# A change to a kernel

A Trainium2 kernel in raw Bass for eight cores. Each change is traced through the code before it is run; then its result is given, and at the end why.

## The inputs

From the reference program:

~~~python
D_MODEL = 1024
BATCH = 1
SEQ = 16384
DEPTH = 1
DEC_BATCH = 128
DEC_SEQ = 1
PAST_LEN = 16384
D_MIX = D_MODEL
D_ATTN = D_MIX // 2
D_POOL = D_MIX - D_ATTN
HEAD_DIM = 64
N_HEADS = D_ATTN // HEAD_DIM
N_KV_HEADS = 2
GROUP = N_HEADS // N_KV_HEADS
D_KV = N_KV_HEADS * HEAD_DIM
WINDOW = 128
BLOCK = 128
POOL_WINDOWS = (2, 4, 8, 16)
N_POOL_GROUPS = len(POOL_WINDOWS)
POOL_GROUP_DIM = D_POOL // N_POOL_GROUPS
POOL_STATE = max(POOL_WINDOWS) - 1
D_IN_PROJ = D_ATTN + 2 * D_KV + D_ATTN + D_POOL + D_POOL
EPS = 1e-6
NEG_INF = -1e30
def setup_inputs(seed: int = 0) -> dict:
    key = jax.random.key(seed)
    ks = jax.random.split(key, 16)
    f32 = jnp.float32
    return {
        "x_prompt": jax.random.normal(ks[0], (BATCH, SEQ, D_MODEL), f32),
        "x_sample": jax.random.normal(ks[1], (DEC_BATCH, DEC_SEQ, D_MODEL), f32),
        "cache_k": jax.random.normal(ks[2], (DEPTH, DEC_BATCH, WINDOW, N_KV_HEADS, HEAD_DIM), f32),
        "cache_v": jax.random.normal(ks[3], (DEPTH, DEC_BATCH, WINDOW, N_KV_HEADS, HEAD_DIM), f32),
        "state_pool": jax.random.normal(ks[4], (DEPTH, DEC_BATCH, POOL_STATE, D_POOL), f32),
        "norm_w": 1.0 + 0.02 * jax.random.normal(ks[5], (DEPTH, D_MODEL), f32),
        "w_in": jax.random.normal(ks[6], (DEPTH, D_MODEL, D_IN_PROJ), f32) * D_MODEL ** -0.5,
        "q_norm_w": 1.0 + 0.02 * jax.random.normal(ks[7], (DEPTH, HEAD_DIM), f32),
        "k_norm_w": 1.0 + 0.02 * jax.random.normal(ks[8], (DEPTH, HEAD_DIM), f32),
        "sinks": 0.5 * jax.random.normal(ks[9], (DEPTH, N_HEADS), f32),
        "w_pool": jax.random.normal(ks[10], (DEPTH, N_POOL_GROUPS, POOL_GROUP_DIM, POOL_GROUP_DIM), f32) * POOL_GROUP_DIM ** -0.5,
        "pool_scale": 1.0 + 0.02 * jax.random.normal(ks[11], (DEPTH, D_POOL), f32),
        "w_out": jax.random.normal(ks[12], (DEPTH, D_MIX, D_MODEL), f32) * D_MIX ** -0.5,
    }
~~~

## The kernel

This version passes the check below. Parts that the changes do not touch are left out, as marked.

~~~python
import numpy as np
from contextlib import ExitStack
import concourse.bass as bass
import concourse.mybir as mybir
from concourse.bass_utils import run_bass_kernel_spmd
F32 = mybir.dt.float32
BF16 = mybir.dt.bfloat16
AF = mybir.ActivationFunctionType
ALU = mybir.AluOpType
AX = mybir.AxisListType
NCORE = 8
DM = 1024
SEQ = 16384
TOK = SEQ // NCORE
TT = 512
NTILE = TOK // TT
NSMP = 128 // NCORE
NCOL = 2304
EPS = 1e-6
POOLW = (2, 4, 8, 16)
C_ID, C_MP, C_MC, C_MF, C_BLK = 0, 128, 256, 384, 512
NCB = 640
NCF = 640
C_QW, C_KW, C_PS, C_SK, C_RC, C_DM, C_EPS, F_ID = 0, 1, 2, 6, 10, 74, 138, 139
NCST = NCF + 267
K, V, U0, Q0, GA0, GP0 = 0, 1, 2, 6, 10, 14
HALO, SMP = "h", "s"
WIDTH = {HALO: 128, SMP: NSMP, 0: TT, 1: TT, 2: TT, 3: TT}
XBLK = ([(HALO, 0, 128)] + [(0, b * 128, 128) for b in range(4)] + [(SMP, 0, NSMP)]
        + [(t, b * 128, 128) for t in range(1, NTILE) for b in range(4)])
XLAST = {HALO: 0, 0: 4, SMP: 5, 1: 9, 2: 13, 3: 17}
XFIRST = {0: 1, 1: 6, 2: 10, 3: 14}
NX = len(XBLK)
NRING = 3
NXB = 4
DENSE = [0, 1, 2]
LAST = NTILE - 1
_CACHE = {}
BEHIND = {
    "PE": {},
    "ACT": {"z": 1.1, "nrm": 0.3, "sc": 0.3, "ssc": 0.6},
    "DVE": {"out": 1.1, "pp": 0.35, "kt": 0.4, "hist": 0.4, "snk": 0.3, "snu": 0.3, "fin_u": 0.3, "ssc": 1.1,
            "sepi": 0.6},
    "POOL": {"eb": 0.5},
    "SP": {"out": 1.6, "snk": 0.9, "snu": 0.9, "fin_u": 0.9},
}
class Line:
    def __init__(self):
        self.marks = []
    def at(self, beat, *step):
        self.marks.append((beat, step))
    def steps(self, engine):
        behind = BEHIND[engine]
        return [step for _, step in sorted(self.marks, key=lambda m: m[0] + behind.get(m[1][0], 0.0))]
def dense(line, beat, src, j):
    line.at(beat, "z", src, j)
    if is_qk(j):
        line.at(beat + 1.5, "nrm", src, j)
        line.at(beat + 2.4, "nq", src, j)
def rows_in(line, n, beat, lag):
    line.at(beat, "xs", n)
    line.at(beat + lag / 3, "xh", n)
    line.at(beat + lag, "xt", n)
    line.at(beat + lag + 0.02, "xe", n)
def startup(line):
    for n in range(6):
        rows_in(line, n, n, 1.0)
    dense(line, 2.2, HALO, K)
    dense(line, 3.2, HALO, V)
    items = [(0, K), (SMP, K), (0, V), (SMP, V)]
    for g in range(4):
        items += [(HALO, U0 + g), (0, U0 + g), (SMP, U0 + g)]
    for c in range(4):
        items += [(0, Q0 + c), (SMP, Q0 + c)]
    for j in range(GA0, GA0 + 8):
        items += [(0, j), (SMP, j)]
    beat = 7.0
    for src, j in items:
        dense(line, beat, src, j)
        if src == 0 and U0 <= j < Q0:
            line.at(beat + 3, "ps", 0, j - U0)
        if src == 0 and Q0 <= j < GA0:
            rows_in(line, XFIRST[1] + j - Q0, beat + 0.1, 2.0)
        if src == 0 and j >= GA0 and j < GP0:
            line.at(beat + 0.2, "pd", 0, j - GA0)
        beat += 1
    return beat
def gates(line, t, base):
    for i, j in enumerate([GP0, GP0 + 1, GP0 + 2, GP0 + 3, GA0, GA0 + 1, GA0 + 2, GA0 + 3]):
        line.at(base + i, "z", t, j)
    for g in range(4):
        line.at(base + 0.1 + 2 * g, "ps", t, g)
        line.at(base + 2.1 + 2 * g, "pd", t, g)
    return base + 8
def attention_block(line, t, b, beat, second, lag):
    line.at(beat, "sc", t, 2 * b)
    line.at(beat + 0.7, "mk", t, 2 * b)
    line.at(beat + second, "sc", t, 2 * b + 1)
    line.at(beat + second + 0.7, "mk", t, 2 * b + 1)
    line.at(beat + lag, "pv", t, 2 * b)
    line.at(beat + lag, "pv", t, 2 * b + 1)
    line.at(beat + lag + 0.5, "ea", t, b)
    line.at(beat + lag + 0.9, "el", t, b)
    line.at(beat + lag + 1.8, "eb", t, b)
def attention(line, t, base):
    nxt, prv = t + 1, t - 1
    outs = [(prv, b, nh) for b in range(4) for nh in range(2)] if prv >= 0 else []
    if t == 0:
        for i, j in enumerate([K, V, Q0, U0, Q0 + 1, U0 + 1, Q0 + 2, U0 + 2, Q0 + 3, U0 + 3]):
            dense(line, base + i, nxt, j)
        for b in range(4):
            attention_block(line, t, b, base + 0.1 + 2.5 * b, 0.9, 2.4)
        span = 11
        line.at(base, "sld")
    elif nxt < NTILE:
        for i in range(4):
            rows_in(line, XFIRST[nxt] + i, base - 0.6 + 0.9 * i, 1.8)
        row = [None] * 4 + [K, V, None, Q0, U0, None, Q0 + 1, U0 + 1, None, Q0 + 2, U0 + 2, None, Q0 + 3, U0 + 3]
        for i, j in enumerate(row):
            if j is None:
                line.at(base + i, "out", *outs.pop(0))
            else:
                dense(line, base + i, nxt, j)
        assert not outs
        for b in range(4):
            attention_block(line, t, b, base + 0.1 + 4 * b, 1.5, 3.3)
        span = 18
    else:
        outs += [(t, b, nh) for b in range(3) for nh in range(2)]
        for i, o in enumerate(outs):
            line.at(base + i + (1.5 if i >= 12 else 0), "out", *o)
        for b in range(4):
            attention_block(line, t, b, base + 0.1 + 3 * b, 1.1, 2.8)
        line.at(base + 17, "out", t, 3, 0)
        line.at(base + 18, "out", t, 3, 1)
        span = 19
    for g in range(4):
        line.at(base + 0.45 + g, "pp", t, g)
    if nxt < NTILE:
        line.at(base + (2.5 if t == 0 else 5.5), "uh", nxt)
    if t == 1:
        line.at(base + 4.7, "snk")
        line.at(base + 5.7, "kt", 0)
        line.at(base + 7.7, "kt", 1)
        line.at(base + 9.7, "hist", 0)
        line.at(base + 11.7, "hist", 1)
        line.at(base + 13.7, "snu")
        for g in range(4):
            line.at(base + 12.2 + 0.1 * g, "spl", g)
        line.at(base + 19.5, "ssc", 0)
        line.at(base + 19.6, "ssc", 1)
        for g in range(4):
            line.at(base + 19.7 + 0.1 * g, "pp", SMP, g)
        span = 20
    return base + span
def sample_merge(line, base):
    line.at(base, "spv")
    line.at(base + 0.01, "sepi")
    line.at(base + 2, "out", SMP, 0, 0)
    line.at(base + 2, "out", SMP, 0, 1)
def make_order():
    line = Line()
    base = startup(line)
    base = attention(line, 0, base)
    for t in range(1, NTILE):
        if t == 2:
            sample_merge(line, base + 2.5)
        if t == LAST:
            line.at(base + 0.5, "fin_kv")
            line.at(base + 4.5, "fin_u")
        base = gates(line, t, base)
        base = attention(line, t, base)
    return {engine: line.steps(engine) for engine in BEHIND}
def is_qk(j):
    return j == K or Q0 <= j < GA0
class Counts:
    def __init__(self, orders):
        self.ring, self.ring_at = [], {}
        self.aux, self.aux_at = [], {}
        self.ring_act, self.ring_dve, self.aux_act, self.aux_dve = {}, {}, {}, {}
        self.nth, tally, self.oblk = {}, {}, []
        for st in orders["PE"]:
            kind = st[0]
            tally[kind] = tally.get(kind, 0) + 1
            self.nth[st] = tally[kind]
            if kind in ("z", "out", "ssc"):
                self._ring(st)
            if kind == "spv":
                self._ring(("sden",))
                self._ring(("sx",))
            if kind in ("xt", "nrm", "pp", "kt", "hist", "snk", "snu", "fin_u"):
                self.aux_at[st] = len(self.aux)
                self.aux.append(st)
            if kind == "out" and st[3] == 0:
                self.oblk.append((st[1], st[2]))
        for st in orders["ACT"]:
            kind = st[0]
            if (kind == "z" and not is_qk(st[2])) or kind == "ssc":
                self.ring_act[st] = len(self.ring_act) + 1
            if kind == "nrm":
                self.aux_act[st] = len(self.aux_act) + 1
        for st in orders["DVE"]:
            kind = st[0]
            if kind == "out":
                self.ring_dve[st] = len(self.ring_dve) + 1
            if kind == "nq":
                self.ring_dve[("z", st[1], st[2])] = len(self.ring_dve) + 1
            if kind == "sepi":
                self.ring_dve[("sden",)] = len(self.ring_dve) + 1
                self.ring_dve[("sx",)] = len(self.ring_dve) + 1
            if kind == "xe":
                self.aux_dve[("xt", st[1])] = len(self.aux_dve) + 1
            if kind in ("pp", "kt", "hist", "snk", "snu", "fin_u"):
                self.aux_dve[st] = len(self.aux_dve) + 1
    def _ring(self, st):
        self.ring_at[st] = len(self.ring)
        self.ring.append(st)
class Queue:
    def __init__(self, handle):
        self.h = handle
        self.seen = {}
    def wait_ge(self, sem, value):
        if self.seen.get(id(sem), 0) < value:
            self.seen[id(sem)] = value
            self.h.wait_ge(sem, value)
def build_program():
    nc = bass.Bass("TRN2", target_bir_lowering=False)
    def din(name, shape):
        return nc.dram_tensor(name, list(shape), F32, kind="ExternalInput").ap()
    def dout(name, shape):
        return nc.dram_tensor(name, list(shape), F32, kind="ExternalOutput").ap()
    xh = din("xh", [TOK + 128, DM])
# ... lines 233 to 245 left out
    ul_d = dout("ulast", [16, 512])
    nks_d = dout("nks", [NSMP, 128, 128])
    nvs_d = dout("nvs", [NSMP, 128, 128])
    nps_d = dout("nps", [NSMP, 15, 512])
    orders = make_order()
    C = Counts(orders)
    nrm_list = [("z", s[1], s[2]) for s in orders["PE"] if s[0] == "nrm"]
    nth = C.nth
    N = NSMP
    with ExitStack() as es:
        def sb(name, shape, dt=F32):
            return es.enter_context(nc.sbuf_tensor(name, list(shape), dt))
        def sem(name):
            return es.enter_context(nc.semaphore(name))
# ... lines 260 to 272 left out
        st = [sb(f"st{i}", [128, 4]) for i in range(NXB)]
        hT = [sb(f"hT{i}", [128, 8, TT], BF16) for i in range(2)]
        hTs = sb("hT2", [128, 8, NSMP], BF16)
        sq = sb("sq", [128, TT], BF16)
# ... lines 277 to 288 left out
        PT = [sb(f"PT{i}", [128, 2, TT], BF16) for i in range(2)]
        rden = sb("rden", [128, TT])
        mixT = [sb(f"mixT{i}", [128, 8, TT], BF16) for i in range(2)]
# ... lines 292 to 294 left out
        KT = ckb
        spf = sb("spf", [120, 2, 512])
        hs = sb("hs", [128, 4, NSMP])
# ... lines 298 to 303 left out
        usf = sb("usf", [16, 512])
# ... lines 305 to 312 left out
        mixTs = sb("mixTs", [128, 8, NSMP], BF16)
        B = [es.enter_context(nc.psum_tensor(f"B{i}", [128, 512], F32)) for i in range(4)]
        BS = es.enter_context(nc.psum_tensor("BS", [128, 1024], F32))
        BPV = es.enter_context(nc.psum_tensor("BPV", [128, 512], F32))
        BDEN = es.enter_context(nc.psum_tensor("BDEN", [128, 512], F32))
        AUX = B[3]
# ... lines 319 to 321 left out
        blkb = cstb[:, C_BLK:C_BLK + 128]
# ... lines 323 to 330 left out
        s_win = [sem(f"win_in{i}") for i in range(9)]
# ... lines 332 to 334 left out
        s_misc, s_nps = sem("small_out"), sem("new_pool_row_out")
        s_cstb, s_ones, s_esink = sem("cstb_in"), sem("ones_made"), sem("esink_made")
        s_ssq, s_slog, s_rstd, s_hn = sem("row_sumsq"), sem("row_log"), sem("row_rstd"), sem("hn_made")
        s_ring, s_ring_act, s_ring_dve = sem("ring_filled"), sem("ring_read_act"), sem("ring_read_dve")
        s_aux, s_aux_act, s_aux_dve = sem("aux_filled"), sem("aux_read_act"), sem("aux_read_dve")
        s_sq, s_rn = sem("sq_made"), sem("qk_rstd_made")
# ... lines 341 to 343 left out
        s_den, s_rlog, s_rden, s_oT, s_mixa = (sem("den_read"), sem("den_log"), sem("rden_made"), sem("oT_made"),
                                               sem("mix_attn_made"))
        s_pns, s_pnb, s_rds, s_sstep, s_dTs, s_mixs = (sem("smp_exp_made"), sem("smp_pnb_made"), sem("smp_rden_step"),
                                                       sem("smp_pool_step"), sem("smp_dT_made"), sem("smp_mix_made"))
        def ring_free(q, label):
            d = C.ring_at[label]
            if d >= NRING:
                old = C.ring[d - NRING]
                if old in C.ring_act:
                    q.wait_ge(s_ring_act, C.ring_act[old])
                else:
                    q.wait_ge(s_ring_dve, C.ring_dve[old])
            return B[DENSE[d % NRING]]
        def ring_bank(label):
            return B[DENSE[C.ring_at[label] % NRING]]
        def aux_free(q, label):
            a = C.aux_at[label]
            if a > 0:
                old = C.aux[a - 1]
                if old in C.aux_act:
                    q.wait_ge(s_aux_act, C.aux_act[old])
                else:
                    q.wait_ge(s_aux_dve, C.aux_dve[old])
        def hT_of(src):
            return hTs if src == SMP else hT[1 if src == HALO else src % 2]
        def kcol(t):
            return 128 + t * TT
        block = es.enter_context(nc.Block())
        @block.tensor
        def _(h):
# ... lines 374 to 376 left out
            for step in orders["PE"]:
                kind = step[0]
                if kind == "xt":
                    n = step[1]
                    rows = XBLK[n][2]
                    pe.wait_ge(s_hn, nth[("xh", n)])
                    aux_free(pe, step)
                    for k in range(8):
                        ins = h.transpose(AUXh[:, k * 128:k * 128 + rows], hn[n % 2][0:rows, k * 128:(k + 1) * 128],
                                          identb[0:rows, 0:rows])
                    ins.then_inc(s_aux, 1)
                elif kind == "z":
                    src, j = step[1], step[2]
                    T = WIDTH[src]
                    pe.wait_ge(s_aux_dve, C.aux_dve[("xt", XLAST[src])])
                    pe.wait_ge(s_win[j // 2], 16)
                    bank = ring_free(pe, step)
                    H = hT_of(src)
                    if j == V:
                        rows = min(T, 128)
                        for bi in range(max(T // 128, 1)):
# ... lines 398 to 401 left out
                    else:
                        for k in range(8):
                            ins = h.matmul(bank[:, 0:T], win[:, j, k, :], H[:, k, 0:T],
                                           start=(k == 0), stop=(k == 7))
                    ins.then_inc(s_ring, 1)
                elif kind == "nrm":
                    src, j = step[1], step[2]
                    T = WIDTH[src]
                    pe.wait_ge(s_sq, nth[step])
                    aux_free(pe, step)
                    h.matmul(AUX[:, 0:T], blkb, sq[:, 0:T], start=True, stop=True).then_inc(s_aux, 1)
                elif kind == "pp":
                    src, g = step[1], step[2]
                    T = WIDTH[src]
                    pe.wait_ge(s_wpool, 16)
                    if src == SMP:
                        pe.wait_ge(s_dTs, nth[("spl", g)])
                        D = dTs
                    else:
                        pe.wait_ge(s_dT, nth[("pd", src, g)])
                        D = dT
# ... lines 423 to 456 left out
                elif kind == "out":
                    src, b, nh = step[1], step[2], step[3]
                    if src == SMP:
                        mx, rows = mixTs, N
                        pe.wait_ge(s_mixs, 1)
                        pe.wait_ge(s_aux_dve, C.aux_dve[("pp", SMP, 3)])
                    else:
                        mx, rows = mixT[src % 2], 128
                        pe.wait_ge(s_mixa, src * 4 + b + 1)
                        pe.wait_ge(s_aux_dve, C.aux_dve[("pp", src, 3)])
                    bank = ring_free(pe, step)
                    for m in range(8):
# ... lines 469 to 471 left out
                    ins.then_inc(s_ring, 1)
                elif kind == "kt":
                    pe.wait_ge(s_ck, 16)
                    aux_free(pe, step)
                    for i in range(8):
                        ins = h.transpose(AUXh[:, i * 128:(i + 1) * 128], ckb[:, step[1] * 8 + i, :], identb)
                    ins.then_inc(s_aux, 1)
                elif kind == "hist":
                    a = step[1]
# ... lines 481 to 539 left out
        def _(h):
# ... lines 541 to 543 left out
            for step in orders["ACT"]:
                kind = step[0]
                if kind == "xs":
                    n = step[1]
                    rows = XBLK[n][2]
                    X, H, ST = xb[n % NXB], hn[n % 2], st[n % NXB]
# ... lines 550 to 561 left out
                elif kind == "z":
                    src, j = step[1], step[2]
                    T = WIDTH[src]
                    bank = ring_bank(step)
                    act.wait_ge(s_ring, C.ring_at[step] + 1)
                    if is_qk(j):
                        i = nth[("nrm", src, j)] - 1
                        if i >= 1:
                            act.wait_ge(s_aux, C.aux_at[("nrm",) + nrm_list[i - 1][1:]] + 1)
                        h.activation(out=sq[:, 0:T], in_=bank[:, 0:T], func=AF.Square).then_inc(s_sq, 1)
                    elif j == V:
                        if src == SMP:
                            h.activation(out=vsf[:], in_=bank[0:N, 0:128], func=AF.Copy)
                            h.activation(out=vsb[:], in_=bank[0:N, 0:128], func=AF.Copy).then_inc(s_ring_act, 1)
                        else:
                            vb, nblk = (0, 1) if src == HALO else (1 + src * 4, 4)
# ... lines 578 to 605 left out
                elif kind == "nrm":
                    src, j = step[1], step[2]
                    T = WIDTH[src]
                    i = nth[step] - 1
                    L = lnb[i % 2]
# ... lines 611 to 639 left out
        def _(h):
# ... lines 641 to 643 left out
            for step in orders["DVE"]:
# ... lines 645 to 657 left out
                elif kind == "nq":
                    src, j = step[1], step[2]
                    T = WIDTH[src]
                    i = nth[("nrm", src, j)] - 1
                    L = lnb[i % 2]
# ... lines 663 to 704 left out
                elif kind == "pp":
                    src, g = step[1], step[2]
                    T = WIDTH[src]
# ... lines 708 to 747 left out
                elif kind == "hist":
                    dve.wait_ge(s_aux, C.aux_at[step] + 1)
                    a = step[1]
                    for g in range(4):
                        ins = h.tensor_reduce(
                            out=hs[:, g, a * 8:(a + 1) * 8],
                            in_=AUX[:, g * 128:g * 128 + 120].rearrange("p (b t) -> p b t", t=15)[:, :, 16 - POOLW[g]:15],
                            axis=AX.X, op=ALU.add)
                    ins.then_inc(s_aux_dve, 1)
                elif kind == "snk":
                    dve.wait_ge(s_aux, C.aux_at[step] + 1)
                    h.tensor_copy(out=ksf[:], in_=AUX[0:N, 0:128]).then_inc(s_aux_dve, 1)
                elif kind == "snu":
                    dve.wait_ge(s_aux, C.aux_at[step] + 1)
                    h.tensor_copy(out=usf[:], in_=AUX[0:N, :]).then_inc(s_aux_dve, 1)
                elif kind == "ssc":
# ... lines 764 to 770 left out
                    h.tensor_tensor(out=rdens[:], in0=ring_bank(("sden",))[:, 0:64].rearrange("p (b c) -> p b c", b=N),
                                    in1=esink[:].unsqueeze(1).to_broadcast([128, N, 4]), op=ALU.add).then_inc(s_ring_dve, 1)
# ... lines 773 to 775 left out
                    h.tensor_tensor(out=oTs[:], in0=ring_bank(("sx",))[:, 0:64].rearrange("p (b c) -> p b c", b=N),
                                    in1=rdens[:], op=ALU.mult).then_inc(s_ring_dve, 1)
# ... lines 778 to 790 left out
                elif kind == "fin_u":
                    dve.wait_ge(s_aux, C.aux_at[step] + 1)
                    dve.wait_ge(s_nps, 16)
                    h.tensor_copy(out=usf[:], in_=AUX[0:16, :]).then_inc(s_aux_dve, 1)
        @block.gpsimd
        def _(h):
            pool = Queue(h)
            h.memset(onesb[:], 1.0).then_inc(s_ones, 1)
            h.dma_start(out=cstb[:], in_=cst_d[:, 0:NCB]).then_inc(s_cstb, 16)
            for gi in range(9):
                h.dma_start(out=win[:, 2 * gi:2 * gi + 2], in_=w_in[:, 2 * gi:2 * gi + 2]).then_inc(s_win[gi], 16)
            h.dma_start(out=wpool[:], in_=w_pool.rearrange("g c d -> c g d")).then_inc(s_wpool, 16)
            shifts = 0
            for step in orders["POOL"]:
                kind = step[0]
                if kind == "uh":
                    t = step[1]
                    pool.wait_ge(s_ring_act, C.ring_act[("z", t - 1, U0 + 3)])
                    pool.wait_ge(s_dT, 4 * t)
                    h.tensor_copy(out=uT[:, :, 0:16], in_=uT[:, :, TT:TT + 16]).then_inc(s_uh, 1)
                elif kind == "ps":
                    t, g = step[1], step[2]
                    w_ = POOLW[g]
                    pool.wait_ge(s_ring_act, C.ring_act[("z", t, U0 + g)])
                    if t > 0:
                        pool.wait_ge(s_uh, t)
                    if nth[step] > 1:
                        pool.wait_ge(s_dT, nth[step] - 1)
                    src_ap, sh, lo = uT[:, g, :], 1, 0
                    for i in range(g + 1):
                        dst = pta if i % 2 == 0 else ptb
                        if i > 0:
                            pool.wait_ge(s_shift, shifts)
                        ins = h.tensor_tensor(out=dst[:, lo + sh:16 + TT], in0=src_ap[:, lo + sh:16 + TT],
                                              in1=src_ap[:, lo:16 + TT - sh], op=ALU.add)
                        if i < g:
                            ins.then_inc(s_shift, 1)
                            shifts += 1
                        src_ap, lo, sh = dst, lo + sh, sh * 2
                    ins.then_inc(s_psum, 1)
                elif kind == "eb":
                    t, b = step[1], step[2]
                    pool.wait_ge(s_oT, nth[step])
                    pool.wait_ge(s_ring_act, C.ring_act[("z", t, GA0 + 3)])
                    h.tensor_tensor(out=mixT[t % 2][:, 0:4, b * 128:(b + 1) * 128],
                                    in0=rden[:].rearrange("p (c q) -> p c q", c=4),
                                    in1=sga[:, :, b * 128:(b + 1) * 128], op=ALU.mult).then_inc(s_mixa, 1)
                if step == ("ps", 0, 0):
                    for m in range(8):
                        h.dma_start(out=wout[:, m:m + 1, :], in_=w_out_v[:, m:m + 1, :]).then_inc(s_wout[m], 16)
                    h.dma_start(out=ckb[:], in_=ck.rearrange("b j d -> j b d")).then_inc(s_ck, 16)
                    h.dma_start(out=cvb[:], in_=cv.rearrange("b j d -> j b d")).then_inc(s_cv, 16)
        @block.sync
        def _(h):
            sp = Queue(h)
            def x_rows(n):
                src, col, rows = XBLK[n]
                if src == SMP:
                    return xs_d
                r0 = 0 if src == HALO else 128 + src * TT + col
                return xh[r0:r0 + 128, :]
            def out_rows(m):
                src, b = C.oblk[m]
                if src == SMP:
                    return xs_d, ys_d, N
                r0 = src * TT + b * 128
                return xh[128 + r0:128 + r0 + 128, :], y_d[r0:r0 + 128, :], 128
# ... lines 858 to 864 left out
            for step in orders["SP"]:
                kind = step[0]
                if kind == "xh":
                    n = step[1] + NXB
                    if n < NX:
                        rows = XBLK[n][2]
                        sp.wait_ge(s_hn, n - NXB + 1)
                        h.dma_start(out=xb[n % NXB][0:rows, :], in_=x_rows(n)).then_inc(s_xb[n % NXB], 16)
                elif step == ("sc", 0, 0):
                    for m in range(2):
                        h.dma_start(out=xr[m][:], in_=out_rows(m)[0]).then_inc(s_xr[m], 16)
                elif kind == "out" and step[3] == 1:
                    m = C.oblk.index((step[1], step[2]))
                    _, dst, rows = out_rows(m)
                    sp.wait_ge(s_ring_dve, C.ring_dve[step])
                    h.dma_start(out=dst, in_=ysb[m % 2][0:rows, :]).then_inc(s_y[m % 2], 16)
                    if m + 2 < len(C.oblk):
# ... lines 882 to 889 left out
                elif kind == "snk":
                    sp.wait_ge(s_aux_dve, C.aux_dve[step])
                    sp.wait_ge(s_ring_act, C.ring_act[("z", SMP, V)])
                    h.dma_start(out=nks_d[:, 127, :], in_=ksf[:]).then_inc(s_misc, 16)
                    h.dma_start(out=nvs_d[:, 127, :], in_=vsf[:]).then_inc(s_misc, 16)
                    nmisc += 2
                elif kind == "snu":
                    sp.wait_ge(s_aux_dve, C.aux_dve[step])
                    h.dma_start(out=nps_d[:, 14, :], in_=usf[:]).then_inc(s_nps, 16)
                elif kind == "fin_kv":
                    sp.wait_ge(s_ring_dve, C.ring_dve[("z", LAST, K)])
                    sp.wait_ge(s_ring_act, C.ring_act[("z", LAST, V)])
                    h.dma_start(out=kl_d, in_=kTf[:]).then_inc(s_misc, 16)
                    h.dma_start(out=vl_d, in_=vlf[:]).then_inc(s_misc, 16)
                    nmisc += 2
                elif kind == "fin_u":
                    sp.wait_ge(s_aux_dve, C.aux_dve[step])
                    h.dma_start(out=ul_d, in_=usf[:]).then_inc(s_misc, 16)
                    nmisc += 1
            sp.wait_ge(s_misc, 16 * nmisc)
            sp.wait_ge(s_nps, 16)
            nout = len(C.oblk)
            sp.wait_ge(s_y[0], 16 * ((nout + 1) // 2))
            sp.wait_ge(s_y[1], 16 * (nout // 2))
    return nc
def _col_perm():
    p = list(range(512, 768))
    p += list(range(1280, 1792))
    for c in range(4):
        p += list(range(c * 64, c * 64 + 64)) + list(range((c + 4) * 64, (c + 4) * 64 + 64))
    for c in range(4):
        p += list(range(768 + c * 64, 768 + c * 64 + 64)) + list(range(768 + (c + 4) * 64, 768 + (c + 4) * 64 + 64))
    p += list(range(1792, 2304))
    return np.array(p)
def _row_perm():
    p = []
    for c in range(4):
        p += list(range(c * 64, c * 64 + 64)) + list(range((c + 4) * 64, (c + 4) * 64 + 64))
    p += list(range(512, 1024))
    return np.array(p)
def _consts(core, q_norm_w, k_norm_w, sinks, pool_scale):
# ... lines 931 to 939 left out
    f[:, C_QW] = np.tile(q_norm_w, 2)
    f[:, C_KW] = np.tile(k_norm_w, 2)
# ... lines 942 to 956 left out
def kernel(x_prompt, x_sample, cache_k, cache_v, state_pool, norm_w, w_in, q_norm_w, k_norm_w, sinks,
# ... lines 958 to 970 left out
    nwb_h = np.ascontiguousarray(np.tile(f(norm_w)[0][None, :], (128, 1)))
# ... lines 972 to 989 left out
    R = res.results
# ... lines 991 to 1001 left out
~~~

## The check

Each version is built for the chip and then run in the instruction-level simulator with its race detector on. The run must end, and the outputs must be finite and agree with the reference within bounds. A version can fail by a data race, a semaphore race, a deadlock, NaN or inf, wrong values, a read of memory that it has not written, or a refusal by the build. The simulator fills memory that was never written with NaN and refuses most reads of bytes that still belong to an earlier tile.

## Change 1, to the kernel above

~~~diff
--- before.py
+++ after.py
@@ -36,141 +36,229 @@
 DENSE = [0, 1, 2]
 LAST = NTILE - 1
 _CACHE = {}
-BEHIND = {
-    "PE": {},
-    "ACT": {"z": 1.1, "nrm": 0.3, "sc": 0.3, "ssc": 0.6},
-    "DVE": {"out": 1.1, "pp": 0.35, "kt": 0.4, "hist": 0.4, "snk": 0.3, "snu": 0.3, "fin_u": 0.3, "ssc": 1.1,
-            "sepi": 0.6},
-    "POOL": {"eb": 0.5},
-    "SP": {"out": 1.6, "snk": 0.9, "snu": 0.9, "fin_u": 0.9},
-}
+ENGINES = ("PE", "ACT", "DVE", "POOL", "SP")
+GROUP = 1.72
+GATES = list(range(GP0, GP0 + 4)) + list(range(GA0, GA0 + 4))
+SMALL = {HALO: 0.45, SMP: 0.22}
 class Line:
     def __init__(self):
-        self.marks = []
-    def at(self, beat, *step):
-        self.marks.append((beat, step))
+        self.marks = {engine: [] for engine in ENGINES}
+        self.now = 0.0
+        self.due = []
+        self.aux_free = 0.0
+        self.pool_free = 0.0
+        self.banks = []
+        self.norms = 0
+    def on(self, engine, time, *step):
+        self.marks[engine].append((time, step))
+    def pe(self, took, *step):
+        self.on("PE", self.now, *step)
+        self.now += took
+    def later(self, time, aux, make, *args):
+        self.due.append((time, len(self.due), aux, make, args))
+        self.due.sort(key=lambda d: d[:2])
+    def fill(self):
+        again = True
+        while again:
+            again = False
+            for d in self.due:
+                if d[0] <= self.now and not (d[2] and self.aux_free > self.now):
+                    self.due.remove(d)
+                    d[3](self, *d[4])
+                    again = True
+                    break
+    def take_bank(self, *label):
+        if len(self.banks) >= NRING:
+            bank = self.banks[-NRING]
+            while bank[1] is None:
+                self.pass_time()
+            while self.now < bank[1]:
+                self.pass_time(bank[1])
+        self.banks.append([label, None])
+    def pass_time(self, until=1e9):
+        at = [max(d[0], self.aux_free if d[2] else 0.0) for d in self.due]
+        self.now = max(self.now, min(at + [until]))
+        self.fill()
+    def read_out(self, time, *label):
+        for bank in self.banks[-NRING:]:
+            if bank[0] == label:
+                bank[1] = time
+    def flush(self):
+        while self.due:
+            self.pass_time()
     def steps(self, engine):
-        behind = BEHIND[engine]
-        return [step for _, step in sorted(self.marks, key=lambda m: m[0] + behind.get(m[1][0], 0.0))]
-def dense(line, beat, src, j):
-    line.at(beat, "z", src, j)
+        return [step for _, step in sorted(self.marks[engine], key=lambda m: m[0])]
+def norm_matmul(line, src, j):
+    line.pe(0.25 if src not in SMALL else 0.1, "nrm", src, j)
+    t = line.now
+    line.on("ACT", t + 0.25, "nrm", src, j)
+    line.on("DVE", t + 1.7, "nq", src, j)
+    line.aux_free = t + 1.0
+    line.read_out(t + 2.6, src, j)
+    line.norms -= 1
+def project(line, src, j):
+    half = SMALL.get(src, GROUP) / 2
+    while is_qk(j) and line.norms == 2:
+        line.pass_time()
+    line.take_bank(src, j)
+    line.pe(half, "z1", src, j)
+    if src not in SMALL:
+        line.fill()
+    line.pe(half, "z", src, j)
+    end = line.now
+    line.on("ACT", end + 0.2, "z", src, j)
+    if not is_qk(j):
+        line.read_out(end + 0.9, src, j)
     if is_qk(j):
-        line.at(beat + 1.5, "nrm", src, j)
-        line.at(beat + 2.4, "nq", src, j)
-def rows_in(line, n, beat, lag):
-    line.at(beat, "xs", n)
-    line.at(beat + lag / 3, "xh", n)
-    line.at(beat + lag, "xt", n)
-    line.at(beat + lag + 0.02, "xe", n)
+        line.norms += 1
+        line.later(end + 0.9, True, norm_matmul, src, j)
+    elif U0 <= j < Q0 and src in (0, 1, 2, 3):
+        g = j - U0
+        start = max(end + 1.0, line.pool_free)
+        line.on("POOL", start, "ps", src, g)
+        line.pool_free = start + 1.25 * (g + 1) + 1.2
+        line.on("DVE", start + 1.25 * (g + 1) + 0.2, "pd", src, g)
+    elif j >= GP0 and src in (0, 1, 2, 3):
+        line.later(max(end + 1.2, line.pool_free), True, pool_proj, src, j - GP0)
+    line.fill()
+def pool_proj(line, src, g):
+    line.pe(0.25 if src not in SMALL else 0.1, "pp", src, g)
+    line.on("DVE", line.now + 0.25, "pp", src, g)
+    line.aux_free = line.now + 1.1
+def output(line, src, b, nh):
+    half = GROUP / 2
+    line.take_bank(src, b, nh)
+    line.pe(half, "out1", src, b, nh)
+    line.fill()
+    line.pe(half, "out", src, b, nh)
+    line.on("DVE", line.now + 0.2, "out", src, b, nh)
+    line.read_out(line.now + 1.0, src, b, nh)
+    if nh == 1:
+        line.on("SP", line.now + 1.2, "out", src, b, nh)
+    line.fill()
+def row_transpose(line, n):
+    line.pe(0.5, "xt", n)
+    line.on("DVE", line.now + 0.25, "xe", n)
+    line.aux_free = line.now + 1.1
+def rows_in(line, n, time):
+    line.on("ACT", time, "xs", n)
+    line.on("DVE", time + 1.9, "xh", n)
+    line.on("SP", time + 3.4, "xh", n)
+    line.later(time + 3.5, True, row_transpose, n)
+def scores(line, t, s):
+    line.pe(0.31, "sc", t, s)
+    line.on("ACT", line.now + 0.25, "sc", t, s)
+    line.on("DVE", line.now + 1.45, "mk", t, s)
+def weighted(line, t, b):
+    line.pe(0.5, "pv", t, 2 * b)
+    line.pe(0.5, "pv", t, 2 * b + 1)
+    end = line.now
+    line.on("DVE", end + 0.25, "ea", t, b)
+    line.on("ACT", end + 1.0, "el", t, b)
+    line.on("DVE", end + 2.4, "eb", t, b)
+    line.on("POOL", end + 3.2, "eb", t, b)
+def attention_block(line, t, b, time):
+    line.later(time, False, scores, t, 2 * b)
+    line.later(time + 2.0, False, scores, t, 2 * b + 1)
+    line.later(time + 4.6, False, weighted, t, b)
 def startup(line):
     for n in range(6):
-        rows_in(line, n, n, 1.0)
-    dense(line, 2.2, HALO, K)
-    dense(line, 3.2, HALO, V)
-    items = [(0, K), (SMP, K), (0, V), (SMP, V)]
-    for g in range(4):
-        items += [(HALO, U0 + g), (0, U0 + g), (SMP, U0 + g)]
+        rows_in(line, n, 3.0 * n)
+    for i, j in enumerate((K, V)):
+        line.now = max(line.now, 3.6 + 3.0 * i)
+        line.fill()
+        project(line, HALO, j)
+    line.flush()
+    for j in (K, V):
+        project(line, 0, j)
+        project(line, SMP, j)
+    for j in range(U0, U0 + 4):
+        project(line, HALO, j)
+        project(line, 0, j)
+        project(line, SMP, j)
+    for j in GATES:
+        project(line, 0, j)
+        project(line, SMP, j)
     for c in range(4):
-        items += [(0, Q0 + c), (SMP, Q0 + c)]
-    for j in range(GA0, GA0 + 8):
-        items += [(0, j), (SMP, j)]
-    beat = 7.0
-    for src, j in items:
-        dense(line, beat, src, j)
-        if src == 0 and U0 <= j < Q0:
-            line.at(beat + 3, "ps", 0, j - U0)
-        if src == 0 and Q0 <= j < GA0:
-            rows_in(line, XFIRST[1] + j - Q0, beat + 0.1, 2.0)
-        if src == 0 and j >= GA0 and j < GP0:
-            line.at(beat + 0.2, "pd", 0, j - GA0)
-        beat += 1
-    return beat
-def gates(line, t, base):
-    for i, j in enumerate([GP0, GP0 + 1, GP0 + 2, GP0 + 3, GA0, GA0 + 1, GA0 + 2, GA0 + 3]):
-        line.at(base + i, "z", t, j)
-    for g in range(4):
-        line.at(base + 0.1 + 2 * g, "ps", t, g)
-        line.at(base + 2.1 + 2 * g, "pd", t, g)
-    return base + 8
-def attention_block(line, t, b, beat, second, lag):
-    line.at(beat, "sc", t, 2 * b)
-    line.at(beat + 0.7, "mk", t, 2 * b)
-    line.at(beat + second, "sc", t, 2 * b + 1)
-    line.at(beat + second + 0.7, "mk", t, 2 * b + 1)
-    line.at(beat + lag, "pv", t, 2 * b)
-    line.at(beat + lag, "pv", t, 2 * b + 1)
-    line.at(beat + lag + 0.5, "ea", t, b)
-    line.at(beat + lag + 0.9, "el", t, b)
-    line.at(beat + lag + 1.8, "eb", t, b)
-def attention(line, t, base):
-    nxt, prv = t + 1, t - 1
+        rows_in(line, XFIRST[1] + c, line.now + 0.5)
+        project(line, 0, Q0 + c)
+        project(line, SMP, Q0 + c)
+    line.flush()
+def gates(line, t):
+    for j in GATES:
+        project(line, t, j)
+        if t == 2 and j == GP0 + 1:
+            sample_merge(line)
+        if t == 2 and GA0 <= j < GA0 + 2:
+            output(line, SMP, 0, j - GA0)
+def attention(line, t):
+    nxt, prv, base = t + 1, t - 1, line.now
     outs = [(prv, b, nh) for b in range(4) for nh in range(2)] if prv >= 0 else []
     if t == 0:
-        for i, j in enumerate([K, V, Q0, U0, Q0 + 1, U0 + 1, Q0 + 2, U0 + 2, Q0 + 3, U0 + 3]):
-            dense(line, base + i, nxt, j)
-        for b in range(4):
-            attention_block(line, t, b, base + 0.1 + 2.5 * b, 0.9, 2.4)
-        span = 11
-        line.at(base, "sld")
+        line.on("SP", base, "sld")
+        line.on("SP", base, "xr0")
+        pitch, row = 6.3, [K, V, Q0, U0, Q0 + 1, U0 + 1, Q0 + 2, U0 + 2, Q0 + 3, U0 + 3]
     elif nxt < NTILE:
         for i in range(4):
-            rows_in(line, XFIRST[nxt] + i, base - 0.6 + 0.9 * i, 1.8)
-        row = [None] * 4 + [K, V, None, Q0, U0, None, Q0 + 1, U0 + 1, None, Q0 + 2, U0 + 2, None, Q0 + 3, U0 + 3]
-        for i, j in enumerate(row):
-            if j is None:
-                line.at(base + i, "out", *outs.pop(0))
-            else:
-                dense(line, base + i, nxt, j)
-        assert not outs
-        for b in range(4):
-            attention_block(line, t, b, base + 0.1 + 4 * b, 1.5, 3.3)
-        span = 18
+            rows_in(line, XFIRST[nxt] + i, base + 0.1 + 2.6 * i)
+        pitch, row = 8.0, [None] * 6 + [K, V, U0, Q0, None, U0 + 1, Q0 + 1, U0 + 2, Q0 + 2, None, U0 + 3, Q0 + 3]
     else:
-        outs += [(t, b, nh) for b in range(3) for nh in range(2)]
-        for i, o in enumerate(outs):
-            line.at(base + i + (1.5 if i >= 12 else 0), "out", *o)
-        for b in range(4):
-            attention_block(line, t, b, base + 0.1 + 3 * b, 1.1, 2.8)
-        line.at(base + 17, "out", t, 3, 0)
-        line.at(base + 18, "out", t, 3, 1)
-        span = 19
+        outs += [(t, b, nh) for b in range(4) for nh in range(2)]
+        pitch, row = 5.0, [None] * 16
+    for b in range(4):
+        attention_block(line, t, b, base + 0.1 + pitch * b)
+    if nxt < NTILE:
+        line.on("POOL", max(base + 0.2, line.pool_free), "uh", nxt)
+    if t == 1:
+        sample_in(line, base)
+    for j in row:
+        if j is None:
+            output(line, *outs.pop(0))
+        else:
+            project(line, nxt, j)
+    line.flush()
+def small(line, kind, *rest):
+    line.pe(0.5, kind, *rest)
+    line.on("DVE", line.now + 0.25, kind, *rest)
+    line.on("SP", line.now + 1.2, kind, *rest)
+    line.aux_free = line.now + 1.1
+def sample_scores(line, hh):
+    line.take_bank("ssc", hh)
+    line.pe(0.5, "ssc", hh)
+    line.read_out(line.now + 0.9, "ssc", hh)
+    line.on("ACT", line.now + 0.25, "ssc", hh)
+    line.on("DVE", line.now + 1.0, "ssc", hh)
+def sample_merge(line):
+    line.take_bank("sden")
+    line.take_bank("sx")
+    line.pe(2.4, "spv")
+    line.on("DVE", line.now + 0.25, "sepi")
+    line.read_out(line.now + 1.5, "sden")
+    line.read_out(line.now + 1.5, "sx")
+def sample_in(line, base):
+    for i, (kind, rest) in enumerate([("snk", ()), ("kt", (0,)), ("kt", (1,)), ("hist", (0,)), ("hist", (1,)),
+                                      ("snu", ())]):
+        line.later(base + 10 + 3 * i, True, small, kind, *rest)
     for g in range(4):
-        line.at(base + 0.45 + g, "pp", t, g)
-    if nxt < NTILE:
-        line.at(base + (2.5 if t == 0 else 5.5), "uh", nxt)
-    if t == 1:
-        line.at(base + 4.7, "snk")
-        line.at(base + 5.7, "kt", 0)
-        line.at(base + 7.7, "kt", 1)
-        line.at(base + 9.7, "hist", 0)
-        line.at(base + 11.7, "hist", 1)
-        line.at(base + 13.7, "snu")
-        for g in range(4):
-            line.at(base + 12.2 + 0.1 * g, "spl", g)
-        line.at(base + 19.5, "ssc", 0)
-        line.at(base + 19.6, "ssc", 1)
-        for g in range(4):
-            line.at(base + 19.7 + 0.1 * g, "pp", SMP, g)
-        span = 20
-    return base + span
-def sample_merge(line, base):
-    line.at(base, "spv")
-    line.at(base + 0.01, "sepi")
-    line.at(base + 2, "out", SMP, 0, 0)
-    line.at(base + 2, "out", SMP, 0, 1)
+        line.on("DVE", base + 26 + 0.2 * g, "spl", g)
+        line.later(base + 29 + g, True, pool_proj, SMP, g)
+def sample_out(line):
+    line.flush()
+    sample_scores(line, 0)
+    sample_scores(line, 1)
 def make_order():
     line = Line()
-    base = startup(line)
-    base = attention(line, 0, base)
+    startup(line)
+    attention(line, 0)
     for t in range(1, NTILE):
-        if t == 2:
-            sample_merge(line, base + 2.5)
         if t == LAST:
-            line.at(base + 0.5, "fin_kv")
-            line.at(base + 4.5, "fin_u")
-        base = gates(line, t, base)
-        base = attention(line, t, base)
-    return {engine: line.steps(engine) for engine in BEHIND}
+            line.on("SP", line.now + 1, "fin_kv")
+            line.later(line.now + 5, True, small, "fin_u")
+        gates(line, t)
+        attention(line, t)
+        if t == 1:
+            sample_out(line)
+    return {engine: line.steps(engine) for engine in ENGINES}
 def is_qk(j):
     return j == K or Q0 <= j < GA0
 class Counts:
@@ -178,12 +266,18 @@
         self.ring, self.ring_at = [], {}
         self.aux, self.aux_at = [], {}
         self.ring_act, self.ring_dve, self.aux_act, self.aux_dve = {}, {}, {}, {}
-        self.nth, tally, self.oblk = {}, {}, []
+        self.nth, self.oblk = {}, []
+        for engine in ENGINES:
+            tally = {}
+            for st in orders[engine]:
+                tally[st[0]] = tally.get(st[0], 0) + 1
+                if st[0] not in ("z", "out"):
+                    assert self.nth.setdefault(st, tally[st[0]]) == tally[st[0]], (engine, st)
         for st in orders["PE"]:
             kind = st[0]
-            tally[kind] = tally.get(kind, 0) + 1
-            self.nth[st] = tally[kind]
-            if kind in ("z", "out", "ssc"):
+            if kind in ("z1", "out1"):
+                self._ring((kind[:-1],) + st[1:])
+            if kind == "ssc":
                 self._ring(st)
             if kind == "spv":
                 self._ring(("sden",))
@@ -273,7 +367,7 @@
         st = [sb(f"st{i}", [128, 4]) for i in range(NXB)]
         hT = [sb(f"hT{i}", [128, 8, TT], BF16) for i in range(2)]
         hTs = sb("hT2", [128, 8, NSMP], BF16)
-        sq = sb("sq", [128, TT], BF16)
+        sq = [sb(f"sq{i}", [128, TT], BF16) for i in range(2)]
         lnb = [sb(f"lnb{i}", [128, TT]) for i in range(2)]
         qTn = [sb(f"qTn{i}", [128, 4, TT], BF16) for i in range(2)]
         qTs = sb("qTn2", [128, 4, NSMP], BF16)
@@ -294,6 +388,7 @@
         cvb = sb("cvb", [128, NSMP, 128], BF16)
         KT = ckb
         spf = sb("spf", [120, 2, 512])
+        usf = spf[0:16, 0, :]
         hs = sb("hs", [128, 4, NSMP])
         PTs = sb("PTs", [128, 2, NSMP, 4], BF16)
         pnf = sb("pnf", [16, 2, 4, NSMP])
@@ -301,7 +396,6 @@
         vsf = sb("vsf", [16, 128])
         vsb = sb("vsb", [16, 128], BF16)
         ksf = sb("ksf", [16, 128])
-        usf = sb("usf", [16, 512])
         rdens = sb("rdens", [128, NSMP, 4])
         oTs = sb("oTs", [128, NSMP, 4])
         kTs = sb("kTs", [128, NSMP], BF16)
@@ -385,31 +479,35 @@
                         ins = h.transpose(AUXh[:, k * 128:k * 128 + rows], hn[n % 2][0:rows, k * 128:(k + 1) * 128],
                                           identb[0:rows, 0:rows])
                     ins.then_inc(s_aux, 1)
-                elif kind == "z":
+                elif kind in ("z1", "z"):
                     src, j = step[1], step[2]
                     T = WIDTH[src]
-                    pe.wait_ge(s_aux_dve, C.aux_dve[("xt", XLAST[src])])
-                    pe.wait_ge(s_win[j // 2], 16)
-                    bank = ring_free(pe, step)
                     H = hT_of(src)
+                    bank = ring_bank(("z", src, j))
+                    if kind == "z1":
+                        pe.wait_ge(s_aux_dve, C.aux_dve[("xt", XLAST[src])])
+                        pe.wait_ge(s_win[j // 2], 16)
+                        ring_free(pe, ("z", src, j))
+                    half = 0 if kind == "z1" else 1
                     if j == V:
-                        rows = min(T, 128)
-                        for bi in range(max(T // 128, 1)):
+                        rows, nblk = min(T, 128), max(T // 128, 1)
+                        for bi in range(half * nblk // 2, (half + 1) * nblk // 2):
                             for k in range(8):
                                 ins = h.matmul(bank[0:rows, bi * 128:(bi + 1) * 128],
                                                H[:, k, bi * 128:bi * 128 + rows], win[:, j, k, :],
                                                start=(k == 0), stop=(k == 7))
                     else:
-                        for k in range(8):
+                        for k in range(4 * half, 4 * half + 4):
                             ins = h.matmul(bank[:, 0:T], win[:, j, k, :], H[:, k, 0:T],
                                            start=(k == 0), stop=(k == 7))
-                    ins.then_inc(s_ring, 1)
+                    if kind == "z":
+                        ins.then_inc(s_ring, 1)
                 elif kind == "nrm":
                     src, j = step[1], step[2]
                     T = WIDTH[src]
                     pe.wait_ge(s_sq, nth[step])
                     aux_free(pe, step)
-                    h.matmul(AUX[:, 0:T], blkb, sq[:, 0:T], start=True, stop=True).then_inc(s_aux, 1)
+                    h.matmul(AUX[:, 0:T], blkb, sq[(nth[step] - 1) % 2][:, 0:T], start=True, stop=True).then_inc(s_aux, 1)
                 elif kind == "pp":
                     src, g = step[1], step[2]
                     T = WIDTH[src]
@@ -454,22 +552,24 @@
                         ins = h.matmul(BPV[hp, :], Vall[:, blk + pc, 64 * hh:64 * hh + 64], pt[:, hh],
                                        start=(pc == 0), stop=(pc == 1), tile_position=(0, 64 * hh))
                     ins.then_inc(s_pv, 1)
-                elif kind == "out":
+                elif kind in ("out1", "out"):
                     src, b, nh = step[1], step[2], step[3]
-                    if src == SMP:
-                        mx, rows = mixTs, N
-                        pe.wait_ge(s_mixs, 1)
-                        pe.wait_ge(s_aux_dve, C.aux_dve[("pp", SMP, 3)])
-                    else:
-                        mx, rows = mixT[src % 2], 128
-                        pe.wait_ge(s_mixa, src * 4 + b + 1)
+                    mx, rows = (mixTs, N) if src == SMP else (mixT[src % 2], 128)
+                    bank = ring_bank(("out", src, b, nh))
+                    if kind == "out1":
+                        if src == SMP:
+                            pe.wait_ge(s_mixs, 1)
+                        else:
+                            pe.wait_ge(s_mixa, src * 4 + b + 1)
                         pe.wait_ge(s_aux_dve, C.aux_dve[("pp", src, 3)])
-                    bank = ring_free(pe, step)
-                    for m in range(8):
+                        ring_free(pe, ("out", src, b, nh))
+                    half = 0 if kind == "out1" else 1
+                    for m in range(4 * half, 4 * half + 4):
                         pe.wait_ge(s_wout[m], 16)
                         ins = h.matmul(bank[0:rows, :], mx[:, m, b * 128:b * 128 + rows],
                                        wout[:, m, nh * 512:(nh + 1) * 512], start=(m == 0), stop=(m == 7))
-                    ins.then_inc(s_ring, 1)
+                    if kind == "out":
+                        ins.then_inc(s_ring, 1)
                 elif kind == "kt":
                     pe.wait_ge(s_ck, 16)
                     aux_free(pe, step)
@@ -566,9 +666,9 @@
                     act.wait_ge(s_ring, C.ring_at[step] + 1)
                     if is_qk(j):
                         i = nth[("nrm", src, j)] - 1
-                        if i >= 1:
-                            act.wait_ge(s_aux, C.aux_at[("nrm",) + nrm_list[i - 1][1:]] + 1)
-                        h.activation(out=sq[:, 0:T], in_=bank[:, 0:T], func=AF.Square).then_inc(s_sq, 1)
+                        if i >= 2:
+                            act.wait_ge(s_aux, C.aux_at[("nrm",) + nrm_list[i - 2][1:]] + 1)
+                        h.activation(out=sq[i % 2][:, 0:T], in_=bank[:, 0:T], func=AF.Square).then_inc(s_sq, 1)
                     elif j == V:
                         if src == SMP:
                             h.activation(out=vsf[:], in_=bank[0:N, 0:128], func=AF.Copy)
@@ -759,7 +859,7 @@
                     h.tensor_copy(out=ksf[:], in_=AUX[0:N, 0:128]).then_inc(s_aux_dve, 1)
                 elif kind == "snu":
                     dve.wait_ge(s_aux, C.aux_at[step] + 1)
-                    h.tensor_copy(out=usf[:], in_=AUX[0:N, :]).then_inc(s_aux_dve, 1)
+                    h.tensor_copy(out=usf, in_=AUX[0:N, :]).then_inc(s_aux_dve, 1)
                 elif kind == "ssc":
                     hh = step[1]
                     dve.wait_ge(s_ring_act, C.ring_act[step])
@@ -791,13 +891,13 @@
                 elif kind == "fin_u":
                     dve.wait_ge(s_aux, C.aux_at[step] + 1)
                     dve.wait_ge(s_nps, 16)
-                    h.tensor_copy(out=usf[:], in_=AUX[0:16, :]).then_inc(s_aux_dve, 1)
+                    h.tensor_copy(out=usf, in_=AUX[0:16, :]).then_inc(s_aux_dve, 1)
         @block.gpsimd
         def _(h):
             pool = Queue(h)
             h.memset(onesb[:], 1.0).then_inc(s_ones, 1)
             h.dma_start(out=cstb[:], in_=cst_d[:, 0:NCB]).then_inc(s_cstb, 16)
-            for gi in range(9):
+            for gi in (0, 1, 2, 7, 8, 5, 6, 3, 4):
                 h.dma_start(out=win[:, 2 * gi:2 * gi + 2], in_=w_in[:, 2 * gi:2 * gi + 2]).then_inc(s_win[gi], 16)
             h.dma_start(out=wpool[:], in_=w_pool.rearrange("g c d -> c g d")).then_inc(s_wpool, 16)
             shifts = 0
@@ -869,8 +969,10 @@
                     if n < NX:
                         rows = XBLK[n][2]
                         sp.wait_ge(s_hn, n - NXB + 1)
+                        if n >= XFIRST[1]:
+                            sp.wait_ge(s_ring, C.ring_at[("z", 0, U0 + 2)] + 1)
                         h.dma_start(out=xb[n % NXB][0:rows, :], in_=x_rows(n)).then_inc(s_xb[n % NXB], 16)
-                elif step == ("sc", 0, 0):
+                elif kind == "xr0":
                     for m in range(2):
                         h.dma_start(out=xr[m][:], in_=out_rows(m)[0]).then_inc(s_xr[m], 16)
                 elif kind == "out" and step[3] == 1:
@@ -895,7 +997,7 @@
                     nmisc += 2
                 elif kind == "snu":
                     sp.wait_ge(s_aux_dve, C.aux_dve[step])
-                    h.dma_start(out=nps_d[:, 14, :], in_=usf[:]).then_inc(s_nps, 16)
+                    h.dma_start(out=nps_d[:, 14, :], in_=usf).then_inc(s_nps, 16)
                 elif kind == "fin_kv":
                     sp.wait_ge(s_ring_dve, C.ring_dve[("z", LAST, K)])
                     sp.wait_ge(s_ring_act, C.ring_act[("z", LAST, V)])
@@ -904,7 +1006,7 @@
                     nmisc += 2
                 elif kind == "fin_u":
                     sp.wait_ge(s_aux_dve, C.aux_dve[step])
-                    h.dma_start(out=ul_d, in_=usf[:]).then_inc(s_misc, 16)
+                    h.dma_start(out=ul_d, in_=usf).then_inc(s_misc, 16)
                     nmisc += 1
             sp.wait_ge(s_misc, 16 * nmisc)
             sp.wait_ge(s_nps, 16)
~~~

### Trace

1. Hunks in order.
 - `BEHIND` goes. `Line` keeps marks per engine, with model clocks for PE, AUX, POOL and ring banks.
 - Order functions are rewritten: gates precede Q in startup, and `pp` moves into the gates.
 - `Counts` takes `nth` per engine, and the ring is indexed at `z1`/`out1`.
 - `sq` becomes two buffers; `usf` becomes `spf[0:16, 0, :]`.
 - PE splits `z` and `out` into halves; ACT Square uses `sq[i % 2]`.
 - DVE and SP use the new `usf`; POOL reorders the nine `win` loads.
 - SP gains an `s_ring` wait on x loads from n = 6, and `xr0` replaces `("sc", 0, 0)`.

2. Split matmuls: are all contractions done once? For j ≠ V, `range(4 * half, 4 * half + 4)` gives k 0..3, then 4..7. Start falls at k = 0 and stop at k = 7. For V with nblk = 4, blocks are 0,1 then 2,3. With nblk = 1 (HALO, SMP), half 0 is `range(0, 0)` and half 1 is `range(0, 1)`. `ins` is used only under `kind == "z"`, so the empty half is harmless. `out` takes m 0..3, then 4..7.

3. Can work between the halves clear an open group's bits? The Trainium skill's PSUM page says `first_mm` clears bits in its own 2 KiB bank and the written quadrants. `fill` emits `nrm`, `pp`, `xt` and small steps into `AUX = B[3]`, `sc` into BS, and `pv` into BPV and BDEN. None is in `DENSE = [0, 1, 2]`. No due item calls `take_bank`, so another ring group cannot enter between z1 and z. Ring index at z1 therefore matches the `s_ring` increment order at z. `ring_free` sits in the first half, before the first write. Closed.

4. `sq`: Square i writes `sq[i % 2]` after nrm i-2 (`if i >= 2`). PE reads `sq[(nth[step] - 1) % 2]`, the same i. For i = 0, 1 nothing is waited for and both buffers are new. `while is_qk(j) and line.norms == 2` emits an older nrm before a third projection, so Square 2 waits for a PE step already ahead. No cycle.

5. `usf` over `spf`: can `snu` overwrite history before `hist` reads it? PE order is snk, kt 0, kt 1, hist 0, hist 1, snu, due 3 apart. DVE snu waits `C.aux_at[step] + 1`; matmuls finish in program order by the TensorE page, so both hist reads precede the write. `fin_u` waits `s_nps` 16, so the outgoing DMA has read the bytes. Shapes are [16, 512] fp32 on both sides. Whether lines 858-864 read `spf` is not shown. Space falls: 2048 bytes leave, 1024 are added.

6. `nth`: do counts agree across engines? The assertion compares all but z and out. `xh` sits at +1.9 on DVE and +3.4 on SP; `eb` at +2.4 and +3.2; `nrm` at PE time and +0.25. All keep order. `ps` n+1 starts no earlier than `pool_free`, which is 1.0 after `pd` n, so POOL's `s_dT` wait of nth-1 names the right increment. `uh` is marked before later `ps`, and the stable sort keeps it first on a tie.

7. Could PE reach z1(nxt, K) before the last `xt` of its tile? For t = 0 startup flushes. For t = 1, with base 0, the transposes are due at 3.6, 6.2, 8.8, 11.4. Playing the first outs with fills: xt near 4.06, 7.28, 8.95; snk near 10.6 holds AUX to 12.2; the fourth xt goes at 12.84, inside the fifth out. K starts after the sixth. For t = 2 no snk competes. Closed.

8. Could `spl` precede `hist` 1 on DVE? spl is at base + 26. hist 1 is due at 22; a nrm just ahead holds AUX for about 1.25, then one half projection passes. DVE sees hist 1 near 25, so order holds, though narrowly. `pp` SMP is due at 29 and after.

9. Moved `pp`: mixT and dT reuse. pp(t) follows all out(t-2) in PE order, so DVE's wait on its own `s_aux` covers mixT. pd(t+1, g) belongs to attention(t); pp(t, g) is due from gates(t). For tile 1, U3 ends about base + 25, pool_free near base + 32, while gates(1) last about 14, so pp(1) is out before the next U. The pd wait lines are left out.

10. hT reuse with the new order: tile 0 now ends with Q, tile 1 rows write `hT[1]`, which HALO used. Each `xt` stands after the older projections on PE; `xe` follows its `s_aux`, so all older reads are complete. `hTs` is written once.

11. Attention buffers: `sc` 2b+2 is due after `weighted` b (5.1 against 4.7 at the tightest pitch), so PT[0] is free in PE order. Next `ea` comes about 5 after the last, beyond POOL eb at +3.2. In the last tile out(3, 3) is issued near 30, pv near 20, eb near 24.

12. Other waits. SP's new wait names z(0, U0+2), which needs rows n ≤ 4; those load before the loop or at xh 0, so no cycle. The `win` tuple holds every gi 0..8, each with its own semaphore. `xr0` is marked on SP at t = 0. `sden` and `sx` take banks before `spv`. SMP `out` comes after `spv` and `pp` SMP in PE order, and `oblk` follows that order.

13. Weighing: no printed line gives a fault. The riskiest new access is DVE's write of `usf` into `spf`, closed by `dve.wait_ge(s_aux, C.aux_at[step] + 1)` with PE order. What remains is a cycle through left-out waits, such as those around spl. The forecast is a pass.

Verdict before the run: it passes the check (chance of passing: 77 in 100).

### Result

The version passed the check.

## Why change 1 passed

A near version deadlocked:

~~~text
DeadlockException: Deadlock detected!
simulate(): machine quiescent with 5 timeline(s) still parked — deadlock:
  Core 0: PE waits for DVE, DVE waits for ACT, ACT waits for PE.
  Core 0: PE is stuck at I-48 (EventSemaphore, just before kernel.py:466): aux_read_dve (Sem145) is 0 and must be >= 1. DVE I-2718 (TensorCopy, kernel.py:721) would add 1, but comes 3 instructions after I-2715, where DVE is stuck; 44 more instructions would add to it.
[cut]
~~~

From that version to this one (the hunks that bear on the fault; 21 others are left out):

~~~diff
--- before.py
+++ after.py
@@ -136,9 +164,9 @@
 def startup(line):
     for n in range(6):
-        rows_in(line, n, 2.4 * n)
-    for src, j in [(HALO, K), (HALO, V)]:
-        line.now += 3.0
+        rows_in(line, n, 3.0 * n)
+    for i, j in enumerate((K, V)):
+        line.now = max(line.now, 3.6 + 3.0 * i)
         line.fill()
-        project(line, src, j)
+        project(line, HALO, j)
     line.flush()
     for j in (K, V):
~~~

The easiest place to break is the first projection of `startup`. `z1` of (HALO, K) waits for `C.aux_dve[("xt", 0)]`, which is 1, and the first step on DVE's list to add to it is `xe` 0, which needs `xt` 0. `xt` 0 is due at model time 3.5.

The passing version sets `line.now = max(line.now, 3.6 + 3.0 * i)` and then fills. At 3.6 `xt` 0 is placed, PE moves to 4.1, and `z1` follows. `xe` 0 falls at 4.35, before `xh` 1 at 4.9.

The near version had `line.now += 3.0`. At 3.0 the fill finds nothing due, so `z1` and `z` go out first. `xt` 0 comes only at 6.45, behind them on the same queue. PE then waits on a count that needs its own later transpose. The message fits: `aux_read_dve` is 0 and must reach 1.

The other two edges follow from the sorted marks. ACT has the HALO K Square at 3.65 ahead of `xs` 2 at 4.8. DVE has `xh` 2 at 6.7 ahead of `xe` 0 at 7.2. The message names the engines but not these steps, so they are likely. The deciding rule is in the code: each engine runs its list in order.

The 21 hunks left out changed as well; no run with this hunk alone is shown.

On a chip. No chip run of this version is shown, and a pass in the simulator leaves that open.

The trace in hindsight. The pass was reached without testing the first projection in startup; step 7 tests tiles 1 to 3 only.

- Step 7, "xt near 4.06, 7.28, 8.95": `fill` loops again after `weighted` ends at 6.42, so the second goes at 6.42.
- Step 7, "inside the fifth out": 12.84 is that output's end, so the fourth `xt` follows both halves.
- Step 12, "needs rows n ≤ 4": PE passes (SMP, K) first, which needs row 5. That row loads at `xh` 1, before the new wait, so it still closes.

Step 13's doubt about left-out waits was a guess, and steps 5 and 9 named left-out lines; the run met no fault there.

To carry over. When each engine's order comes from model times, play the first steps as well as the steady tiles, and check that every step a count depends on stands before the wait for that count wherever both are on one queue, as `xt` 0 must before the first `z1`.
